# A change to a kernel

A Trainium2 kernel in raw Bass for eight cores. Each change is traced through the code before it is run; then its result is given, and at the end why.

## The inputs

From the reference program:

~~~python
D_MODEL = 2048
BATCH = 4
SEQ = 2048
DEPTH = 1
DEC_BATCH = 128
DEC_SEQ = 8
PAST_LEN = 8192
N_META = 16
HEAD_DIM = 64
ATTN_WIDTH = D_MODEL // 2
CONV_CH = D_MODEL - ATTN_WIDTH
N_HEADS = ATTN_WIDTH // HEAD_DIM
N_KV_HEADS = 4
GQA_GROUP = N_HEADS // N_KV_HEADS
KV_WIDTH = N_KV_HEADS * HEAD_DIM
IN_COLS = ATTN_WIDTH + 2 * KV_WIDTH + 2 * CONV_CH
WINDOW = 128
BLOCK = 128
ROPE_THETA = 500000.0
ROT_DIM = HEAD_DIM // 4
CONV_K = 31
D_FF = 4 * D_MODEL
RMS_EPS = 1e-6
LN_EPS = 1e-5
MASK_VALUE = -1e30
def setup_inputs(seed: int = 0) -> dict:
    key = jax.random.key(seed)
    ks = jax.random.split(key, 20)
    f32 = jnp.float32
    nrm = lambda k, shape, scale: jax.random.normal(k, shape, f32) * scale
    return {
        'x_prompt': nrm(ks[0], (BATCH, SEQ, D_MODEL), 1.0),
        'x_sample': nrm(ks[1], (DEC_BATCH, DEC_SEQ, D_MODEL), 1.0),
        'cache_k': nrm(ks[2], (DEPTH, DEC_BATCH, WINDOW, N_KV_HEADS, HEAD_DIM), 1.0),
        'cache_v': nrm(ks[3], (DEPTH, DEC_BATCH, WINDOW, N_KV_HEADS, HEAD_DIM), 1.0),
        'state_conv': nrm(ks[4], (DEPTH, DEC_BATCH, CONV_K - 1, CONV_CH), 0.5),
        'meta_tokens': nrm(ks[5], (N_META, D_MODEL), 1.0),
        'norm_mix': 1.0 + nrm(ks[6], (DEPTH, D_MODEL), 0.02),
        'w_in': nrm(ks[7], (DEPTH, D_MODEL, IN_COLS), D_MODEL ** -0.5),
        'attn_sinks': nrm(ks[8], (DEPTH, N_HEADS), 0.5),
        'w_dw': nrm(ks[9], (DEPTH, CONV_K, CONV_CH), CONV_K ** -0.5),
        'b_dw': nrm(ks[10], (DEPTH, CONV_CH), 0.02),
        'conv_ln_g': 1.0 + nrm(ks[11], (DEPTH, CONV_CH), 0.02),
        'conv_ln_b': nrm(ks[12], (DEPTH, CONV_CH), 0.02),
        'w_out': nrm(ks[13], (DEPTH, ATTN_WIDTH + CONV_CH, D_MODEL), (ATTN_WIDTH + CONV_CH) ** -0.5),
        'norm_mlp': 1.0 + nrm(ks[14], (DEPTH, D_MODEL), 0.02),
        'w_up': nrm(ks[15], (DEPTH, D_MODEL, D_FF), D_MODEL ** -0.5),
        'w_down': nrm(ks[16], (DEPTH, D_FF, D_MODEL), D_FF ** -0.5),
        'norm_final': 1.0 + nrm(ks[17], (D_MODEL,), 0.02),
    }
~~~

## The kernel

This version passes the check below. Parts that the changes do not touch are left out, as marked.

~~~python
import numpy as np
from contextlib import ExitStack
import concourse.bass as bass
import concourse.mybir as mybir
from concourse.bass_utils import run_bass_kernel_spmd
F32 = mybir.dt.float32
BF16 = mybir.dt.bfloat16
AF = mybir.ActivationFunctionType
ALU = mybir.AluOpType
D = 2048
NCORES = 8
HW = 616
def _a32(x):
    return (x + 31) // 32 * 32
def build_nc():
    nc = bass.Bass("TRN2", target_bir_lowering=False)
    def din(name, shape):
        return nc.dram_tensor(name, shape, F32, kind="ExternalInput").ap()
    def dout(name, shape):
        return nc.dram_tensor(name, shape, F32, kind="ExternalOutput").ap()
    xin = din("xin", [1280, D])
    ckT = din("ckT", [128, 16 * 2 * 128])
# ... lines 23 to 46 left out
    with es:
# ... lines 48 to 50 left out
        def alloc(name, shape, dtype, at=None):
# ... lines 52 to 60 left out
            if at is None:
                cur[0] = off + _a32(nbytes)
            return t
        def sem(name):
            return es.enter_context(nc.semaphore(name))
        xT = alloc("xT", [128, 16, 1280], BF16)
        KT = alloc("KT", [128, 2, 1280], BF16)
# ... lines 68 to 76 left out
        QT = alloc("QT", [128, 2, 9, 512], BF16)
        ATc = alloc("ATc", [128, 8, 1152], BF16)
        AT = alloc("AT", [128, 16, 1152], BF16, at=offs["QT"])
        W = [alloc("W%d" % i, [128, 16, 512], BF16) for i in range(2)]
# ... lines 81 to 112 left out
        UT = [alloc("UT%d" % i, [128, 1056 + HW], BF16, at=offs["gbc"] + i * 3360) for i in range(2)]
        sig = [alloc("sig%d" % i, [128, 416], F32, at=offs["xnb0"] + i * 1664) for i in range(2)]
        diag = [alloc("diag%d" % i, [128, 32, 32], BF16, at=offs["xnb0"] + 3328 + i * 2048) for i in range(2)]
        MT = alloc("MT", [128, 4, 1664], BF16, at=offs["ATc"])
        yb = alloc("yb", [128, 8, 384], BF16, at=offs["xnb0"])
# ... lines 118 to 125 left out
        PB = [es.enter_context(nc.psum_tensor("pb%d" % i, [128, 512], F32)) for i in range(4)]
        sc45 = es.enter_context(nc.psum_tensor("sc45", [128, 1024], F32))
        PB += [sc45[:, 0:512], sc45[:, 512:1024]]
        PB += [es.enter_context(nc.psum_tensor("pb%d" % i, [128, 512], F32)) for i in (6, 7)]
        S4 = sc45[:].rearrange("p (i j) -> p i j", j=256)
        def pbf(i):
            return PB[i][:].bitcast(BF16)[:, 0:512].rearrange("p (j t) -> p j t", j=4)
        def pbh(i):
            return PB[i][:].bitcast(BF16)
        s_pool = sem("s_pool")
        s_ident = sem("s_ident")
# ... lines 137 to 166 left out
        s_qt = sem("s_qt")
        s_qe = sem("s_qe")
        d_kvo = sem("d_kvo")
        s_gb = sem("s_gb")
        s_ga = sem("s_ga")
        s_sig = sem("s_sig")
        s_u = sem("s_u")
        d_hist = [sem("d_hist%d" % i) for i in range(2)]
        d_m = sem("d_m")
        s_diag = sem("s_diag")
        s_cm = sem("s_cm")
        s_y = sem("s_y")
        d_kc = sem("d_kc")
        d_vc = sem("d_vc")
# ... lines 181 to 197 left out
        s_uot = sem("s_uot")
# ... lines 199 to 210 left out
        s_t2 = sem("s_t2")
        s_silu = sem("s_silu")
        d_h = [sem("d_h%d" % i) for i in range(5)]
        s_om = sem("s_om")
        s_oh = sem("s_oh")
        s_um = sem("s_um")
        s_ur = sem("s_ur")
        s_ua = sem("s_ua")
        s_dm = sem("s_dm")
        s_dh = sem("s_dh")
        d_y = sem("d_y")
        wtiles = [("qkv", i) for i in (2, 0, 1)] + [("ab", i) for i in range(4)] + [("oa", 0), ("oa", 1), ("oc", 0), ("oc", 1)]
        for s_ in range(4):
            wtiles += [("up", s_, i) for i in range(4)] + [("down", s_, i) for i in range(4)]
        wcount = []
        tot = [0, 0]
        for t, wt in enumerate(wtiles):
            tot[t % 2] += 0 if t == 0 else 32 if wt[0] == "ab" else 16
            wcount.append(tot[t % 2])
        T_AB, T_OUT, T_MLP = 3, 7, 11
        wlast = [(s_qm, 10), (s_qm, 19), (s_qm, 28)] + [(s_ga, 6 * (i + 1)) for i in range(4)] + \
            [(s_om, 18 * (i + 1)) for i in range(4)]
        for s_ in range(4):
            wlast += [(s_um, 12 * (4 * s_ + i + 1)) for i in range(4)]
            wlast += [(s_dm, 9 * (4 * s_ + i + 1)) for i in range(4)]
        TG = [(96, 480), (480, 864), (864, 1280)]
        qitems = [(ti, b) for ti in (2, 0, 1) for b in range(0 if ti == 2 else 1, 10)]
        nq = len(qitems)
        n_copies = 0
        qc_after = []
        for (ti, b) in qitems:
            n_copies += 1 if ti < 2 else (3 if b in (8, 9) else 2)
            qc_after.append(n_copies)
        n_sums = 0
        ra_after = []
        for (ti, b) in qitems:
            n_sums += 4 if (ti == 2 and b in (8, 9)) else 2
            ra_after.append(n_sums)
        units = [(9, kvh) for kvh in range(4)] + \
            [(qbk, jp, ip) for qbk in range(1, 9) for jp in range(2) for ip in range(2)]
        NU = len(units)
        CP = (1, 2, 0)
        MID = []
        step = [0, 0]
        def half():
            MID.append(("h1" if step[1] == 0 else "h2", step[0], 0))
            step[0], step[1] = (step[0], 1) if step[1] == 0 else (step[0] + 1, 0)
        for c in range(8):
            MID.append(("d", c, 0))
            for tg in range(3):
                MID.append(("g", c, tg))
                half()
                if tg == 1 and c > 0:
                    MID.append(("c", c - 1, 2))
                elif tg == 2 and c > 0:
                    MID.append(("c", c - 1, 0))
                    half()
                MID.append(("v", c, tg))
                half()
            if c > 0:
                MID.append(("c", c - 1, 1))
                half()
            if 0 < c < 7:
                half()
        MID += [("s", 0, 0), ("s", 1, 0)]
        half()
        for fill in ("aa", "a", "a", "2a", "0", "a", "1", "a", "a"):
            for f in fill:
                MID.append(("a", sum(m[0] == "a" for m in MID), 0) if f == "a" else ("c", 7, int(f)))
            half()
        while step[0] < NU + 3:
            half()
        def uporder(s_, ft):
            if s_ == 0 and ft == 0:
                return [(fc, tg) for tg in range(3) for fc in range(4)]
            return [(fc, tg) for fc in range(4) for tg in range(3)]
        def Hview(ut):
            return ut[:, 1056:1664].rearrange("p (s j) -> p s j", j=38)
        def hb(b):
            return h[:, :, b - 1, :]
        LB = [(0, 1), (4, 5), (0, 1)]
        OUT = [(0, b) for b in (1, 2, 3, 4, 5, 6, 7, 9, 8)] + [(dg, b) for dg in range(1, 4) for b in range(1, 10)]
        OUT += [(dg, b) for dg in range(2) for b in range(1, 10)] + [(dg, b) for b in range(1, 10) for dg in (2, 3)]
        OB = [i % 3 if i < 8 else (2, 3, 6, 7)[i % 4] if i < 36 else i % 4 for i in range(72)]
        OP = [max([j for j in range(i) if OB[j] == OB[i]] + [-1]) for i in range(72)]
        LN_PE = {9 + 2 * j: (j // 2, j % 2) for j in range(6)}
        LN_DVE = {13: [("v", 0, 0)], 16: [("v", 1, 0)], 20: [("v", 2, 0)]}
        for j in range(12):
            LN_DVE.setdefault(13 + 2 * j, []).append(("c" if j < 6 else "s", (j % 6) // 2, j % 2))
        def dve_groups(n):
            return (0, 2) if n < 10 else (0,)
        def act_groups(n):
            return (1, 3) if n < 10 else (1, 2, 3)
        def evd_after(n):
            return 2 * (n + 1) if n < 10 else 20 + n - 9
        def eva_after(n):
            return 2 * (n + 1) if n < 10 else 20 + 3 * (n - 9)
        def wwait(e, t):
            e.wait_ge(d_w[t % 2], wcount[t])
        def pe_norm_tr(e, n, xb):
            e.wait_ge(s_xn, n + 1)
            for g in range(4):
                if n >= 1 and g in dve_groups(n - 1):
                    e.wait_ge(s_evd, evd_after(n - 2) + dve_groups(n - 1).index(g) + 1)
                elif n >= 1:
                    e.wait_ge(s_eva, eva_after(n - 2) + act_groups(n - 1).index(g) + 1)
                for j in range(4):
                    c = g * 4 + j
                    ins = e.transpose(pbf(4 + g)[:, j, :], xb[:, c * 128:(c + 1) * 128], ident[:])
                ins.then_inc(s_tr, 1)
# ... lines 321 to 340 left out
                e.wait_ge(s_w0[q], 1)
                for qi in range(2):
                    if q == 0:
                        e.wait_ge(s_evd, 2 * (qi + 1))
                        e.wait_ge(s_eva, 2 * (qi + 1))
                    for kc in range(4 * q, 4 * q + 4):
                        ins = e.matmul(PB[qi][:], xT[:, kc, qi * 128:(qi + 1) * 128], W[0][:, kc, :],
                                       start=(kc == 0), stop=(kc == 15))
                    if q == 3:
                        ins.then_inc(s_qm, 1)
        def pe_qkv_tr(e, qi):
            ti, b = qitems[qi]
            k, k3 = qi % 2, qi % 3
            e.wait_ge(s_ra, ra_after[qi])
            if qi >= 2:
                e.wait_ge(s_qe, qi - 1)
            for i in range(4 if ti < 2 else 2):
                ins = e.transpose(pbf(2 + k)[:, i, :], qb[k3][:, i * 128:(i + 1) * 128], ident[:])
            ins.then_inc(s_qt, 1)
        def pe_gate(e, c, tg):
            t0, t1_ = TG[tg]
            i = 3 * c + tg
            Wt = W[(T_AB + c // 2) % 2]
            wwait(e, T_AB + c // 2)
            if i >= 2:
                e.wait_ge(s_u, i - 1)
            else:
                e.wait_ge(s_qc, qc_after[-1])
                e.wait_ge(s_rm, 2 * nq)
                e.wait_ge(s_qe, nq)
            o = 256 + (c % 2) * 128
            for kc in range(16):
                ins = e.matmul(PB[(2 * i) % 3][:, 0:t1_ - t0], Wt[:, kc, o:o + 128], xT[:, kc, t0:t1_],
                               start=(kc == 0), stop=(kc == 15))
            ins.then_inc(s_gb, 1)
        def pe_value(e, c, tg):
            t0, t1_ = TG[tg]
            i = 3 * c + tg
            Wt = W[(T_AB + c // 2) % 2]
            if i >= 1:
                e.wait_ge(s_sig, i)
            o = (c % 2) * 128
            for kc in range(16):
                ins = e.matmul(PB[(2 * i + 1) % 3][:, 0:t1_ - t0], Wt[:, kc, o:o + 128], xT[:, kc, t0:t1_],
                               start=(kc == 0), stop=(kc == 15))
            ins.then_inc(s_ga, 1)
        def pe_conv(e, c, g):
            bank, dg = PB[3], diag[c % 2]
            e.wait_ge(s_diag, c + 1)
            e.wait_ge(d_m, 256 * (c + 1))
            if 3 * c + CP[g] > 0:
                e.wait_ge(s_y, 3 * c + CP[g])
            else:
                e.wait_ge(s_qe, nq)
            if c == 7:
                e.wait_ge(s_uop, 2)
            for m in range(8):
                for q in range(4):
                    if g < 2:
                        o = g * 512 + 4 * m
                        out, rhs = bank[32 * q:32 * q + 32, 0:512], MT[:, q, o:o + 512]
                    else:
                        out = bank[32 * q:32 * q + 32, 0:128].rearrange("p (s t) -> p s t", t=8)
                        rhs = MT[:, q, 1054:1662].rearrange("p (s j) -> p s j", j=38)[:, :, 4 * m:4 * m + 8]
                    ins = e.matmul(out, dg[:, 4 * m + q, :], rhs, start=(m == 0), stop=(m == 7),
                                   tile_position=(0, 32 * q))
            ins.then_inc(s_cm, 1)
        def pe_scores(e, a):
            qbk = units[a][0]
            if a >= 1:
                e.wait_ge(s_ex, a)
            else:
                e.wait_ge(s_evd, 20)
                e.wait_ge(s_eva, 20)
                e.wait_ge(s_qe, nq)
                e.wait_ge(d_kc, 16)
            if qbk < 9:
                _, jp, ip = units[a]
                for i in range(2):
                    for x in range(2):
                        r = slice(64 * x, 64 * x + 64)
                        ins = e.matmul(S4[:, 2 * x + i, :], QT[r, jp, qbk - 1, (2 * ip + i) * 128:(2 * ip + i) * 128 + 128],
                                       KT[r, jp, (qbk - 1) * 128:(qbk + 1) * 128], start=True, stop=True)
            else:
                kvh = units[a][1]
                jp, h0 = kvh // 2, (kvh % 2) * 64
                for i in range(4):
                    q_i = QT[h0:h0 + 64, jp, 8, i * 128:(i + 1) * 128]
                    e.matmul(S4[:, i, 128:256], q_i, KT[h0:h0 + 64, jp, 1152:1280], start=True, stop=True)
                    for s4 in range(4):
                        ins = e.matmul(S4[32 * s4:32 * s4 + 32, i, 0:128], q_i[:, 32 * s4:32 * s4 + 32],
                                       KcT[h0:h0 + 64, 4 * i + s4, jp, :], start=True, stop=True,
                                       tile_position=(h0, 32 * s4))
            ins.then_inc(s_sc, 1)
        def pe_ptr(e, a):
            pb = Pb[a % 2]
            e.wait_ge(s_ex, a + 1)
            if a >= 1:
                e.wait_ge(s_pe, a)
            for j in range(8 if units[a][0] == 9 else 4):
                ins = e.transpose(pbh(6)[:, j * 128:(j + 1) * 128], pb[:, j % 4, (j // 4) * 128:(j // 4) * 128 + 128],
                                  ident[:])
            ins.then_inc(s_pt, 1)
# ... lines 444 to 463 left out
        def pe_otr(e, a):
            ob = Ob[a % 2][:].rearrange("p i d -> p (i d)")
            e.wait_ge(s_ob, a + 1)
            if a >= 1:
                e.wait_ge(s_at, a)
            for k in range(2):
                ins = e.transpose(pbh(7)[:, 528 + k * 128:656 + k * 128], ob[:, k * 128:(k + 1) * 128], ident[:])
            ins.then_inc(s_ot, 1)
        def pe_step(e, what, n):
            if what == "h1":
                if n < NU:
                    pe_scores(e, n)
            else:
                if 0 <= n - 1 < NU:
                    pe_ptr(e, n - 1)
                if 0 <= n - 3 < NU:
                    pe_otr(e, n - 3)
                if 0 <= n - 2 < NU:
                    pe_values(e, n - 2)
        def pe_states(e, prompt):
            e.wait_ge(s_u, 24)
            if prompt:
                e.wait_ge(s_y, 21)
            n, c0 = (32, 0) if prompt else (128, 32)
            for half_ in range(2):
                for j in range(4):
                    ins = e.transpose(PB[2 * prompt + half_][0:n, j * 128:(j + 1) * 128],
                                      uf[:, half_ * 4 + j, c0:c0 + n], identf[:])
                ins.then_inc(s_uot, 1)
        def pe_ln(e, tg, q):
            if tg == 0:
                e.wait_ge(s_oh, 8)
            elif tg == 1:
                e.wait_ge(s_ex, NU)
            elif q == 0:
                e.wait_ge(s_mean, 1)
            else:
# ... lines 501 to 505 left out
        def pe_out(e, i):
# ... lines 507 to 509 left out
            if i < 2:
                e.wait_ge(s_uos, i + 1)
            elif i == 2:
                e.wait_ge(s_uop, 1)
            if i < 8:
                e.wait_ge(s_at, 4 if b == 9 else 4 + 4 * b)
            elif i == 8:
                e.wait_ge(s_at, NU)
                e.wait_ge(s_pe, NU)
                e.wait_ge(s_y, 24)
            if OP[i] >= 0:
                e.wait_ge(s_oh, OP[i] + 1)
# ... lines 522 to 533 left out
        def pe_up(e, s_, ft, q):
# ... lines 535 to 537 left out
            wwait(e, tile)
            if s_ == 0 and ft == 0:
                e.wait_ge(s_evd, evd_after(9 + 3 * (tg + 1)))
                e.wait_ge(s_eva, eva_after(9 + 3 * (tg + 1)))
# ... lines 542 to 565 left out
        def pe_program(e):
# ... lines 567 to 570 left out
            e.wait_ge(s_ident, 1)
            for i in range(nq + 3):
                if i == 2:
                    pe_qkv_first(e)
                if i < 10:
                    pe_norm_tr(e, i, xnb_a[i % 3])
                if 2 <= i - 1 < nq:
                    pe_qkv_proj(e, i - 1)
                if 0 <= i - 3 < nq:
                    pe_qkv_tr(e, i - 3)
            for what, c, tg in MID:
                if what == "g":
                    pe_gate(e, c, tg)
                elif what == "v":
                    pe_value(e, c, tg)
                elif what == "c":
                    pe_conv(e, c, tg)
                elif what in ("h1", "h2"):
                    pe_step(e, what, c)
                elif what == "s":
                    pe_states(e, c)
                elif what == "a":
                    pe_out(e, c)
            for i in range(8, 72):
# ... lines 595 to 597 left out
                dg, b = OUT[i]
                if i >= 54 and dg == 3 and b >= 3:
                    pe_norm_tr(e, 10 + b - 3, xnb_b[(b - 2) % 3])
            for s_ in range(4):
                for ft in range(4):
                    for q in range(12):
                        pe_up(e, s_, ft, q)
                        if s_ == 0 and ft == 0 and q in (1, 2):
                            pe_norm_tr(e, 16 + q, xnb_b[(7 + q) % 3])
                for dg in range(4):
                    for b in range(1, 10):
                        pe_down(e, s_, dg, b)
        def act_x_block(e, b):
            sc = 2 * b
            e.wait_ge(d_xs[b % 4], 16 * (b // 4 + 1))
            if b >= 3:
                e.wait_ge(s_tr, 4 * (b - 2))
            e.activation(out=xnb_a[b % 3][:], in_=xs[b % 4][:], func=AF.Square, scale=float(1.0 / np.sqrt(D)),
                         accum_out=stat[:, sc:sc + 1]).then_inc(s_sq, 1)
            e.wait_ge(s_sq, b + 1)
            e.activation(out=stat[:, sc + 1:sc + 2], in_=stat[:, sc:sc + 1], func=AF.Sqrt,
                         bias=1e-6).then_inc(s_sqrt, 1)
        def act_sq_part(e, n, blk, dg, scr):
            if n >= 2:
                e.wait_ge(s_sqp, n - 1)
            e.activation(out=scr, in_=h[:, dg, blk - 1, :], func=AF.Square, scale=float(1.0 / np.sqrt(D)),
                         accum_out=sqp[:, 9 * (n // 36) + blk - 1, dg:dg + 1]).then_inc(s_sqp, 1)
        def act_sqrt(e, n, sc):
            e.wait_ge(s_ms, n - 9)
            e.activation(out=stat[:, sc + 1:sc + 2], in_=stat[:, sc:sc + 1], func=AF.Sqrt,
                         bias=1e-6).then_inc(s_sqrt, 1)
        def act_norm_ev(e, n, dst, blk):
            for g in act_groups(n):
                e.wait_ge(s_tr, 4 * n + g + 1)
                e.activation(out=dst[:, g * 4:(g + 1) * 4, blk * 128:(blk + 1) * 128], in_=pbf(4 + g),
                             func=AF.Copy).then_inc(s_eva, 1)
        def act_qkv_copy(e, qi):
            ti, b = qitems[qi]
            k, k3 = qi % 2, qi % 3
            bank = PB[k]
            e.wait_ge(s_qm, qi + 1)
            if qi >= 3:
                e.wait_ge(s_qt, qi - 2)
            if ti < 2:
                e.activation(out=qb[k3][:].rearrange("p (i u d) -> p u i d", u=2, d=64),
                             in_=bank[:].rearrange("p (u i d) -> p u i d", u=2, d=64),
                             func=AF.Copy).then_inc(s_qc, 1)
            else:
                e.activation(out=qb[k3][:, 0:256], in_=bank[:, 0:256], func=AF.Copy).then_inc(s_qc, 1)
                e.activation(out=Vg[:, b, :, 0:64], in_=bank[:, 256:512].rearrange("p (h d) -> p h d", d=64),
                             func=AF.Copy).then_inc(s_qc, 1)
                if b in (8, 9):
                    e.activation(out=kvf[k][:], in_=bank[:], func=AF.Copy).then_inc(s_qc, 1)
        def act_qkv_ev(e, qi):
            ti, b = qitems[qi]
            src = pbf(2 + qi % 2)
            e.wait_ge(s_qt, qi + 1)
            if ti < 2:
                e.wait_ge(s_xn, 10)
                e.wait_ge(s_sq, 10)
            if ti < 2 and b < 9:
                ins = e.activation(out=QT[:, ti, b - 1, :].rearrange("p (i t) -> p i t", i=4), in_=src, func=AF.Copy)
            elif ti < 2:
                ins = e.activation(out=QT[:, ti, 8, :].rearrange("p (s i t) -> p i s t", i=4, t=8),
                                   in_=src.rearrange("p i (s t) -> p i s t", t=8), func=AF.Copy)
            else:
                ins = e.activation(out=KT[:, :, b * 128:(b + 1) * 128], in_=src[:, 0:2, :], func=AF.Copy)
            ins.then_inc(s_qe, 1)
        def act_gate(e, c, tg):
            i = 3 * c + tg
            n = TG[tg][1] - TG[tg][0]
            e.wait_ge(s_gb, i + 1)
            if i >= 2:
                e.wait_ge(s_u, i - 1)
            else:
                e.wait_ge(s_tr, 40)
                e.wait_ge(s_xn, 10)
            e.activation(out=sig[i % 2][:, 0:n], in_=PB[(2 * i) % 3][:, 0:n], func=AF.Tanh,
                         scale=0.5).then_inc(s_sig, 1)
        def act_exp(e, a):
            k = a % 2
# ... lines 679 to 690 left out
        def act_ln(e, tg, q):
            src = yT[:, :, tg * 384:(tg + 1) * 384]
            if tg == 0:
                e.wait_ge(s_y, 24)
                if q == 1:
                    e.wait_ge(d_m, 2048)
            else:
                e.wait_ge(s_lm, 2 * tg + q - 1)
            if q == 0:
                e.activation(out=yb[:], in_=src, func=AF.Copy).then_inc(s_yb, 1)
            else:
                e.activation(out=ysq[:], in_=src, func=AF.Square).then_inc(s_yb, 1)
        def act_mean(e, tg):
            e.wait_ge(s_lm, 2 * tg + 1)
            e.activation(out=mean[tg][:], in_=PB[LB[tg][0]][:, 0:384], func=AF.Identity,
                         scale=1.0 / 1024).then_inc(s_mean, 1)
        def act_rstd(e, tg):
            e.wait_ge(s_var, tg + 1)
            e.activation(out=rstd[tg][:], in_=rstd[tg][:], func=AF.Ln, bias=1e-5).then_inc(s_ln, 1)
            e.wait_ge(s_ln, tg + 1)
            e.activation(out=rstd[tg][:], in_=rstd[tg][:], func=AF.Exp, scale=-0.5).then_inc(s_rstd, 1)
        def act_silu(e, tg, c):
            c0, c1 = tg * 384, (tg + 1) * 384
            e.wait_ge(s_t2, 2 * tg + c // 4 + 1)
            if tg == 0 and c == 0:
                e.wait_ge(s_cm, 24)
            e.activation(out=ATc[:, c, c0:c1], in_=yT[:, c, c0:c1], func=AF.Silu, scale=convp[:, c, 1:2],
                         bias=convp[:, c, 2:3]).then_inc(s_silu, 1)
        def act_program(e):
            for j in range(nq + 6):
                if 0 <= j - 4 < nq:
                    act_qkv_copy(e, j - 4)
                if j == 2:
# ... lines 724 to 726 left out
                    e.activation(out=W[0][:, 8:12, :], in_=wst[2][:], func=AF.Copy).then_inc(s_w0[2], 1)
                elif 4 <= j <= 11:
                    act_norm_ev(e, j - 2, xT, j - 2)
                if j < 10:
                    act_x_block(e, j)
                if 0 <= j - 6 < nq:
                    act_qkv_ev(e, j - 6)
            for what, c, tg in MID:
                if what == "g":
                    act_gate(e, c, tg)
                elif what == "h1" and c < NU:
                    act_exp(e, c)
                elif what == "s" and c == 0:
                    for half_ in range(2):
                        e.wait_ge(s_uot, half_ + 1)
# ... lines 742 to 757 left out
            for i in range(36, 72):
                dg, b = OUT[i]
                e.wait_ge(s_oh, i + 1)
                act_sq_part(e, i - 36, b, dg, sqscr[i % 2][:])
                if dg == 2 and b >= 4:
                    act_norm_ev(e, 10 + b - 4, xT2, b - 4)
                if dg == 3:
# ... lines 765 to 787 left out
        def g4():
            return gbc[:].rearrange("p (d n) -> p d n", d=4)
        def dve_norm(e, n, src, dst, sc, gain):
            rs = stat[:, sc + 1:sc + 2]
            e.wait_ge(s_sqrt, n + 1)
            e.reciprocal(rs, rs).then_inc(s_rc, 1)
            e.wait_ge(s_rc, n + 1)
            e.scalar_tensor_tensor(out=dst, in0=src, scalar=rs, in1=gain, op0=ALU.mult,
                                   op1=ALU.mult).then_inc(s_xn, 1)
        def dve_norm_end(e, blk):
            n = 18 + blk
            rs = stat[:, 41 + 2 * blk:42 + 2 * blk]
            e.wait_ge(s_sqrt, n + 1)
            e.reciprocal(rs, rs).then_inc(s_rc, 1)
            e.wait_ge(s_rc, n + 1)
            e.wait_ge(s_hg, 18 + blk)
            hq = h[:, 3, blk - 1, :]
            e.scalar_tensor_tensor(out=hq, in0=hq, scalar=rs, in1=gbc[:, 1536:2048], op0=ALU.mult,
                                   op1=ALU.mult).then_inc(s_xn, 1)
            hv = h[:, 0:3, blk - 1, :] if blk < 9 else h[:, 2, 8, :]
            e.tensor_scalar(hv, hv, rs, None, op0=ALU.mult).then_inc(s_xn, 1)
        def dve_ms(e, n, blk, sc):
            e.wait_ge(s_sqp, 18 + 2 * blk if n < 19 else 63 + blk)
            e.tensor_reduce(out=stat[:, sc:sc + 1], in_=sqp[:, n - 10, :], op=ALU.add,
                            axis=mybir.AxisListType.X).then_inc(s_ms, 1)
        def dve_norm_ev(e, n, dst, blk):
            for g in dve_groups(n):
                e.wait_ge(s_tr, 4 * n + g + 1)
                e.tensor_copy(dst[:, g * 4:(g + 1) * 4, blk * 128:(blk + 1) * 128], pbf(4 + g)).then_inc(s_evd, 1)
        def dve_rope(e, qi):
            ti, b = qitems[qi]
            k, k3 = qi % 2, qi % 3
            nh = 8 if ti < 2 else 4
            outp = ti == 2 and b in (8, 9)
            psrc = PB[k][:, 0:64 * nh].rearrange("p (h d) -> p h d", d=64)
            r = rt[k][:].rearrange("p a b -> p (a b)").rearrange("p (h a d) -> p h a d", a=2, d=16)[:, 0:nh]
# ... lines 824 to 836 left out
            else:
# ... lines 838 to 840 left out
                for dst in [qb[k3][:, 0:256]] + ([kvf[k][:, 0:256]] if outp else []):
                    dv = dst.rearrange("p (h d) -> p h d", d=64)
                    dsts.append([dv[:, :, 0:8], dv[:, :, 8:16]])
            for do in dsts:
                for j in range(2):
                    e.tensor_tensor(out=do[j], in0=ra[j], in1=rb[j], op=ALU.add).then_inc(s_ra, 1)
        def dve_consts(e):
            e.wait_ge(s_pool, 3)
            e.tensor_copy(ident[:], identf[:]).then_inc(s_ident, 1)
            e.tensor_reduce(out=pat[:], in_=identf[:].rearrange("p (a i) -> p i a", i=32), op=ALU.add,
                            axis=mybir.AxisListType.X).then_inc(s_pat, 1)
            e.wait_ge(s_pat, 1)
            e.tensor_scalar(pat[:], pat[:], 0.5, None, op0=ALU.mult).then_inc(s_pat, 1)
            for q in range(4):
                e.wait_ge(s_gm, q + 1)
                e.tensor_copy(gbc[:, q * 512:(q + 1) * 512], PB[q][:]).then_inc(s_gc, 1)
        def dve_diag(e, c):
            if c == 0:
                e.wait_ge(d_convp, 16)
                e.wait_ge(d_convw, 16)
                e.wait_ge(s_pat, 2)
                e.wait_ge(s_tr, 40)
            if c >= 2:
                e.wait_ge(s_cm, 3 * (c - 1))
            e.tensor_tensor(out=diag[c % 2][:], in0=pat[:].unsqueeze(1).to_broadcast([128, 32, 32]),
                            in1=convw[:, c, :].unsqueeze(2).to_broadcast([128, 32, 32]),
                            op=ALU.mult).then_inc(s_diag, 1)
        def dve_u(e, c, tg):
            t0, t1_ = TG[tg]
            n = t1_ - t0
            i = 3 * c + tg
            ut, sg, ba = UT[c % 2], sig[i % 2], PB[(2 * i + 1) % 3]
            if tg == 0 and c >= 2:
                e.wait_ge(d_m, 256 * (c - 1))
            if tg == 2:
                e.wait_ge(d_hist[c % 2], 16 * (c // 2 + 1))
                hv = Hview(ut)[:, :, 0:30]
                e.tensor_scalar(hv, hv, 2.0, None, op0=ALU.mult)
            e.wait_ge(s_ga, i + 1)
            e.wait_ge(s_sig, i + 1)
            if tg < 2:
                e.scalar_tensor_tensor(out=ut[:, t0 - 96:t1_ - 96], in0=sg[:, 0:n], scalar=1.0, in1=ba[:, 0:n],
                                       op0=ALU.add, op1=ALU.mult).then_inc(s_u, 1)
            else:
                e.scalar_tensor_tensor(out=ut[:, 768:1056], in0=sg[:, 0:288], scalar=1.0, in1=ba[:, 0:288],
                                       op0=ALU.add, op1=ALU.mult)
                e.scalar_tensor_tensor(out=Hview(ut)[:, :, 30:38],
                                       in0=sg[:, 288:416].rearrange("p (s t) -> p s t", t=8), scalar=1.0,
                                       in1=ba[:, 288:416].rearrange("p (s t) -> p s t", t=8),
                                       op0=ALU.add, op1=ALU.mult)
                e.scalar_tensor_tensor(out=uf[:, c, :], in0=sg[:, 256:416], scalar=1.0, in1=ba[:, 256:416],
                                       op0=ALU.add, op1=ALU.mult).then_inc(s_u, 1)
        def dve_y(e, c, g):
            bank, n = PB[3], 512 if g < 2 else 128
            e.wait_ge(s_cm, 3 * c + CP[g] + 1)
            if c == 0 and g == 2:
                e.wait_ge(d_kvo, 34 * 16)
                e.wait_ge(s_qt, nq)
            elif c == 4 and g == 2:
                e.wait_ge(s_sc, 4)
                e.wait_ge(s_pv, 4)
            e.tensor_scalar(yT[:, c, g * 512:g * 512 + n], bank[:, 0:n], convp[:, c, 0:1], None,
                            op0=ALU.add).then_inc(s_y, 1)
        def q22(t):
            return t[:].rearrange("p (x i) -> p x i", x=2)
        def dve_max(e, a):
            qbk = units[a][0]
            k = a % 2
            e.wait_ge(s_sc, a + 1)
            if a == 0:
                e.wait_ge(d_masks, 16)
                e.wait_ge(d_sink, 16)
                e.tensor_scalar(nsnk[:], snk[:], -1.0, None, op0=ALU.mult).then_inc(s_nsk, 1)
                e.wait_ge(s_nsk, 1)
            if qbk < 9:
                if qbk == 1:
                    e.tensor_tensor(out=S4[:, :, 0:128], in0=S4[:, :, 0:128],
                                    in1=masks[:, 0, :].unsqueeze(1).to_broadcast([128, 4, 128]),
                                    op=ALU.add).then_inc(s_mk, 1)
                    e.wait_ge(s_mk, a + 1)
                e.copy_predicated(S4[:, :, 0:128],
                                  masks[:, 1, :].bitcast(mybir.dt.uint16).unsqueeze(1).to_broadcast([128, 4, 128]),
                                  S4[:, :, 128:256]).then_inc(s_mg, 1)
                e.wait_ge(s_mg, a - 3)
                _, jp, ip = units[a]
                sin = S4[:, :, 0:128]
                sk4 = nsnk[:, 8 * jp:8 * jp + 8].rearrange("p (x i) -> p x i", x=2)[:, :, 2 * ip:2 * ip + 2]
            else:
                e.tensor_tensor(out=S4[:, :, :], in0=S4[:, :, :],
                                in1=masks[:, 4:12, :].rearrange("p (i u) j -> p i (u j)", u=2),
                                op=ALU.add).then_inc(s_mk, 1)
                e.wait_ge(s_mk, a + 1)
                kvh = units[a][1]
                sin = S4[:, :, :]
                sk4 = nsnk[:, 16 + kvh:17 + kvh].unsqueeze(2).to_broadcast([128, 2, 2])
            e.tensor_reduce(out=mx[k][:], in_=sin, op=ALU.max, axis=mybir.AxisListType.X).then_inc(s_rx, 1)
            e.wait_ge(s_rx, a + 1)
            if a >= 2:
                e.wait_ge(s_ex, a - 1)
            e.scalar_tensor_tensor(out=q22(negm[k]), in0=q22(mx[k]), scalar=-0.125, in1=sk4, op0=ALU.mult,
# ... lines 941 to 945 left out
        def dve_pt(e, a):
# ... lines 947 to 951 left out
            if units[a][0] == 9:
                e.tensor_copy(pt[:].rearrange("p u i t -> p (u i t)"), pbh(6)).then_inc(s_pe, 1)
                return
            e.tensor_tensor(out=pt[:, 1, :, :], in0=src, in1=masks[:, 2, :].unsqueeze(1).to_broadcast([128, 4, 128]),
                            op=ALU.mult)
# ... lines 957 to 971 left out
        def dve_oev(e, a):
# ... lines 973 to 977 left out
            if qbk < 9:
                _, jp, ip = units[a]
                e.tensor_copy(QT[:, jp, qbk - 1, :].rearrange("p (x i t) -> p x i t", x=2, i=2)[:, :, ip, :],
                              ot.rearrange("p (x t) -> p x t", x=2)).then_inc(s_at, 1)
                return
            kvh = units[a][1]
            jp, ho = kvh // 2, (kvh % 2) * 256
# ... lines 985 to 993 left out
        def dve_step(e, what, n):
            if what == "h1":
                if n < NU:
                    dve_max(e, n)
            else:
                if 0 <= n - 1 < NU:
                    dve_pt(e, n - 1)
                if 0 <= n - 2 < NU:
                    dve_onorm(e, n - 2)
                if 0 <= n - 3 < NU:
                    dve_oev(e, n - 3)
        def dve_var(e, tg):
            e.wait_ge(s_mean, tg + 1)
            e.tensor_tensor(out=rstd[tg][:], in0=mean[tg][:], in1=mean[tg][:], op=ALU.mult).then_inc(s_msq, 1)
            e.wait_ge(s_lm, 2 * tg + 2)
            e.wait_ge(s_msq, tg + 1)
            e.scalar_tensor_tensor(out=rstd[tg][:], in0=PB[LB[tg][1]][:, 0:384], scalar=1.0 / 1024, in1=rstd[tg][:],
                                   op0=ALU.mult, op1=ALU.subtract).then_inc(s_var, 1)
        def dve_center(e, tg, half_):
            yv = yT[:, 4 * half_:4 * half_ + 4, tg * 384:(tg + 1) * 384]
            e.wait_ge(s_mean, tg + 1)
            e.wait_ge(s_yb, 2 * tg + 2)
            e.tensor_tensor(out=yv, in0=yv, in1=mean[tg][:].unsqueeze(1).to_broadcast([128, 4, 384]),
                            op=ALU.subtract).then_inc(s_t1, 1)
        def dve_scale(e, tg, half_):
            yv = yT[:, 4 * half_:4 * half_ + 4, tg * 384:(tg + 1) * 384]
            e.wait_ge(s_t1, 2 * tg + half_ + 1)
            e.wait_ge(s_rstd, tg + 1)
            e.tensor_tensor(out=yv, in0=yv, in1=rstd[tg][:].unsqueeze(1).to_broadcast([128, 4, 384]),
                            op=ALU.mult).then_inc(s_t2, 1)
        def dve_out(e, i):
            dg, b = OUT[i]
            hv = h[:, dg, b - 1, :]
            if i == 0:
                e.wait_ge(d_h[0], 16)
            elif i == 4:
                e.wait_ge(d_h[4], 16)
            elif i < 36 and b == 1:
                e.wait_ge(d_h[dg], 16)
            elif i >= 36:
                e.wait_ge(s_oh, OUT.index((dg, b)) + 1)
            e.wait_ge(s_om, i + 1)
            e.tensor_tensor(out=hv, in0=hv, in1=PB[OB[i]][:], op=ALU.add).then_inc(s_oh, 1)
        def dve_w0(e, q):
            e.wait_ge(d_w0[q], 16)
            e.tensor_copy(W[0][:, 4 * q:4 * q + 4, :], wst[q][:]).then_inc(s_w0[q], 1)
        def dve_program(e):
            dve_consts(e)
            for j in range(nq + 4):
                if 0 <= j - 4 < nq:
                    dve_rope(e, j - 4)
                if j == 2:
# ... lines 1046 to 1048 left out
                    dve_w0(e, 3)
                elif 4 <= j <= 11:
                    dve_norm_ev(e, j - 2, xT, j - 2)
                if j < 10:
                    if j == 0:
                        e.wait_ge(s_gc, 4)
                    dve_norm(e, j, xs[j % 4][:], xnb_a[j % 3][:], 2 * j, gbc[:])
            for what, c, tg in MID:
                if what == "d":
                    dve_diag(e, c)
                elif what == "v":
                    dve_u(e, c, tg)
                elif what == "c":
                    dve_y(e, c, tg)
                elif what in ("h1", "h2"):
                    dve_step(e, what, c)
                elif what == "s" and c == 1:
                    for half_ in range(2):
                        e.wait_ge(s_uot, 3 + half_)
                        e.tensor_scalar(uop[:, half_ * 512:(half_ + 1) * 512], PB[2 + half_][0:32, :], 0.5, None,
                                        op0=ALU.mult).then_inc(s_uop, 1)
                elif what == "a":
                    dve_out(e, c)
            for i in range(8, 72):
                dg, b = OUT[i]
                if i >= 54 and dg == 3 and b >= 4:
                    dve_norm_ev(e, 10 + b - 4, xT2, b - 4)
                dve_out(e, i)
                for what, tg, half_ in LN_DVE.get(i, ()):
                    if what == "v":
                        dve_var(e, tg)
                    elif what == "c":
                        dve_center(e, tg, half_)
                    else:
                        dve_scale(e, tg, half_)
                if i >= 54 and dg == 3:
                    if b >= 2:
                        if b == 2:
                            e.wait_ge(d_gbc, 16)
                        elif b >= 5:
                            e.wait_ge(s_tr, 4 * (10 + b - 4))
                        dve_norm(e, 10 + b - 2, hb(b - 1), xnb_b[(b - 1) % 3][:].rearrange(
# ... lines 1091 to 1095 left out
            for s_ in range(4):
                for n in range(48 * s_, 48 * s_ + 48):
# ... lines 1098 to 1100 left out
                    e.wait_ge(s_ur, n + 1)
                    if n % 48 == 0 and s_ > 0:
                        e.wait_ge(s_dm, 36 * s_)
                    elif n == 0:
                        e.wait_ge(s_om, 72)
                    e.tensor_tensor(out=AT[:, ft * 4 + fc, tg * 384:(tg + 1) * 384], in0=r[:], in1=r[:],
# ... lines 1107 to 1109 left out
                for dg in range(4):
                    for b in range(1, 10):
# ... lines 1112 to 1116 left out
                        e.tensor_tensor(out=hv, in0=hv, in1=PB[6 + i % 2][:], op=ALU.add).then_inc(s_dh, 1)
                        if s_ == 3 and dg == 3:
                            if 2 <= b <= 8:
                                dve_norm_end(e, b - 1)
# ... lines 1121 to 1124 left out
        def pool_load_w(e, t):
# ... lines 1126 to 1128 left out
            if wt[0] == "ab":
                for part, c0 in ((0, 1536 + 256 * wt[1]), (1, 2560 + 256 * wt[1])):
                    e.dma_start(out=W[k][:, :, part * 256:(part + 1) * 256],
                                in_=w_in[:, c0:c0 + 256].rearrange("(kc p) n -> p kc n", p=128)).then_inc(d_w[k], 16)
                return
            if wt[0] in ("oa", "oc"):
                r0 = 0 if wt[0] == "oa" else 1024
                e.dma_start(out=W[k][:].rearrange("p (c u) n -> p c (u n)", u=2),
                            in_=w_out[r0:r0 + 1024, 1024 * wt[1]:1024 * wt[1] + 1024].rearrange(
                                "(c p) n -> p c n", p=128)).then_inc(d_w[k], 16)
                return
            wd, r0, c0 = {"qkv": (w_in, 0, 512 * wt[-1]),
                          "up": (w_up, 0, wt[1] * 2048 + 512 * wt[-1]),
# ... lines 1142 to 1144 left out
        def pool_hist(e, c):
            if c >= 2:
                e.wait_ge(d_m, 256 * (c - 1))
            e.dma_start(out=UT[c % 2][:, 1056:1056 + HW], in_=stT[:, c, :]).then_inc(d_hist[c % 2], 16)
        def pool_gain(e, dg):
            if dg == 0:
                e.wait_ge(d_gbc, 32)
            for b in range(1, 10):
                hv = h[:, dg, b - 1, :]
                e.wait_ge(s_sqp, 36 + 9 * dg + b)
                e.tensor_tensor(out=hv, in0=hv, in1=gbc[:, dg * 512:(dg + 1) * 512], op=ALU.mult).then_inc(s_hg, 1)
        def pool_program(e):
            e.memset(onesf[:], 1.0).then_inc(s_pool, 1)
            e.memset(identf[:], 0.0).then_inc(s_pool, 1)
            e.wait_ge(s_pool, 2)
            e.affine_select(identf[:], identf[:], pattern=[[-1, 128]], compare_op=ALU.not_equal, fill=1.0, base=0,
                            channel_multiplier=1).then_inc(s_pool, 1)
            e.memset(ones[:], 1.0).then_inc(s_pool, 1)
# ... lines 1163 to 1182 left out
            for t in range(7, len(wtiles)):
                pool_load_w(e, t)
                if t >= len(wtiles) - 2:
                    pool_gain(e, t - len(wtiles) + 2)
            pool_gain(e, 2)
        def sp_shift(e, c):
            e.wait_ge(s_u, 3 * c + 3)
            if c >= 1:
                e.wait_ge(s_cm, 3 * c)
            for q in range(4):
                for a_ in range(4):
                    e.dma_start(out=MT[32 * a_:32 * a_ + 32, q, :],
                                in_=UT[c % 2][32 * q:32 * q + 32, 2 + a_:1666 + a_]).then_inc(d_m, 16)
        def sp_h(e, dg, b0, b1, sem_):
            e.dma_start(out=h[:, dg, b0 - 1:b1 - 1, :], in_=xin[b0 * 128:b1 * 128, dg * 512:(dg + 1) * 512].rearrange(
                "(b p) n -> p b n", p=128)).then_inc(sem_, 16)
        def sp_program(e):
            e.dma_start(out=grow[:], in_=gains_d[0:1, :]).then_inc(d_grow, 16)
            e.dma_start(out=xs[0][:], in_=xin[0:128, :]).then_inc(d_xs[0], 16)
            e.dma_start(out=xs[1][:], in_=xin[128:256, :]).then_inc(d_xs[1], 16)
            for b, q in ((None, 0), (None, 1), (None, 2), (2, 3), (3, None)):
                if b is not None:
                    e.dma_start(out=xs[b][:], in_=xin[b * 128:(b + 1) * 128, :]).then_inc(d_xs[b], 16)
                if q is not None:
                    e.dma_start(out=wst[q][:].rearrange("p a b -> p (a b)"), in_=w_kv[q]).then_inc(d_w0[q], 16)
            e.dma_start(out=ropecs[:].rearrange("p a b c -> p (a b c)"), in_=ropecs_d).then_inc(d_rope, 16)
            e.dma_start(out=convp[:].rearrange("p a b -> p (a b)"), in_=convp_d).then_inc(d_convp, 16)
            e.dma_start(out=convw[:].rearrange("p a b -> p (a b)"), in_=convw_d).then_inc(d_convw, 16)
            e.dma_start(out=snk[:], in_=sinks_d).then_inc(d_sink, 16)
            for b in range(4, 10):
                e.wait_ge(s_xn, b - 3)
                e.dma_start(out=xs[b % 4][:], in_=xin[b * 128:(b + 1) * 128, :]).then_inc(d_xs[b % 4], 16)
            e.wait_ge(s_ra, ra_after[8])
            e.dma_start(out=nkp_o, in_=kvf[0][:, 0:256]).then_inc(d_kvo, 16)
            e.dma_start(out=nvp_o, in_=kvf[0][:, 256:512]).then_inc(d_kvo, 16)
            e.wait_ge(s_ra, ra_after[9])
            for s_ in range(16):
                st9 = kvf[1][s_ * 8:(s_ + 1) * 8, :]
                e.dma_start(out=nks_o[s_, 120:128, :], in_=st9[:, 0:256]).then_inc(d_kvo, 16)
                e.dma_start(out=nvs_o[s_, 120:128, :], in_=st9[:, 256:512]).then_inc(d_kvo, 16)
            for c in range(8):
                if c == 7:
                    e.wait_ge(s_ga, 24)
                    sp_h(e, 0, 1, 5, d_h[0])
                    sp_h(e, 0, 5, 10, d_h[4])
                sp_shift(e, c)
            sp_h(e, 1, 1, 10, d_h[1])
            e.wait_ge(s_uos, 2)
            for s_ in range(16):
                e.dma_start(out=ncs_o[s_, 22:30, :], in_=uo[s_ * 8:(s_ + 1) * 8, :]).then_inc(d_ncs, 16)
            e.wait_ge(s_uop, 2)
            e.dma_start(out=ncp_o, in_=uop[:]).then_inc(d_ncp, 16)
            e.wait_ge(s_sc, NU)
            e.wait_ge(s_pv, NU)
            sp_h(e, 2, 1, 10, d_h[2])
            e.wait_ge(s_ot, NU)
            e.wait_ge(d_ncs, 256)
            e.wait_ge(d_ncp, 16)
            sp_h(e, 3, 1, 10, d_h[3])
            e.wait_ge(s_lm, 6)
            e.dma_start(out=gbc[:], in_=gains_d[1].partition_broadcast(128)).then_inc(d_gbc, 16)
            wwait(e, T_MLP + 2)
            e.dma_start(out=nks_o[:, 0:120, :], in_=ck_raw[:, 8:128, :]).then_inc(d_raw, 16)
            wwait(e, T_MLP + 4)
            e.dma_start(out=nvs_o[:, 0:120, :], in_=cv_raw[:, 8:128, :]).then_inc(d_raw, 16)
            wwait(e, T_MLP + 6)
            e.dma_start(out=ncs_o[:, 0:22, :], in_=st_raw[:, 8:30, :]).then_inc(d_raw, 16)
            e.wait_ge(s_xn, 19)
            e.dma_start(out=gbc[:], in_=gains_d[2].partition_broadcast(128)).then_inc(d_gbc, 16)
            for b in range(1, 9):
                e.wait_ge(s_xn, 19 + 2 * b)
                e.dma_start(out=y_o[(b - 1) * 128:b * 128, :].rearrange("p (d n) -> p d n", d=4),
                            in_=hb(b)).then_inc(d_y, 16)
            for q in (3, 2):
                e.wait_ge(s_xn, 39 - q)
                e.dma_start(out=y_o[1024:1152, q * 512:(q + 1) * 512], in_=h[:, q, 8, :]).then_inc(d_y, 16)
            e.wait_ge(d_raw, 48)
            e.wait_ge(d_kvo, 34 * 16)
            e.wait_ge(d_ncs, 256)
            e.wait_ge(d_ncp, 16)
            e.wait_ge(d_y, 176)
        with nc.Block() as block:
            @block.tensor
            def _(e):
                pe_program(e)
            @block.scalar
            def _(e):
                act_program(e)
            @block.vector
            def _(e):
                dve_program(e)
            @block.gpsimd
            def _(e):
                pool_program(e)
            @block.sync
            def _(e):
                sp_program(e)
    return nc
_NC_CACHE = {}
def _consts(hf):
# ... lines 1283 to 1302 left out
    for g in range(4):
        m[:, 4 + 2 * g] = np.where(j > (q % 8), f32(0.0), f32(-1e30))
        m[:, 5 + 2 * g] = np.where(((j // 8) == 4 * g + q // 32) & ((j % 8) <= (q % 8)), f32(0.0), f32(-1e30))
    return ropecs, m.reshape(128, 12 * 128)
def kernel(x_prompt, x_sample, cache_k, cache_v, state_conv, meta_tokens, norm_mix, w_in, attn_sinks,
           w_dw, b_dw, conv_ln_g, conv_ln_b, w_out, norm_mlp, w_up, w_down, norm_final):
# ... lines 1309 to 1324 left out
    rows = np.tile(np.repeat(np.arange(4), 8), 4)
# ... lines 1326 to 1334 left out
    for c in range(NCORES):
# ... lines 1336 to 1351 left out
        sp[:, :, 0:608].reshape(128, 8, 16, 38)[:, :, :, 0:30] = st.reshape(16, 30, 8, 128).transpose(3, 2, 0, 1)
        in_maps.append({
            "xin": xin, "ckT": ckT, "cvK": cvK,
            "ck_raw": np.ascontiguousarray(ck.reshape(16, 128, 256)),
# ... lines 1356 to 1361 left out
    R = res.results
# ... lines 1363 to 1370 left out
    for c in range(NCORES):
# ... lines 1372 to 1381 left out
        ncs[0, 16 * c:16 * (c + 1)] = r["ncs"]
    return (y_prompt, y_sample, nkp, nvp, ncp, nks, nvs, ncs)
~~~

## The check

Each version is built for the chip and then run in the instruction-level simulator with its race detector on. The run must end, and the outputs must be finite and agree with the reference within bounds. A version can fail by a data race, a semaphore race, a deadlock, NaN or inf, wrong values, a read of memory that it has not written, or a refusal by the build. The simulator fills memory that was never written with NaN and refuses most reads of bytes that still belong to an earlier tile. The race detector takes semaphore waits and drains, with what follows from them, as order. Queue order serves between TensorE's matmuls and transposes, except in the row-tile case below; on another engine it does not order a compute instruction's write after an earlier compute instruction's read, whatever the distance. It also counts as data races, when nothing orders them, two engines on one PSUM bank and 32-partition quadrant, reads included; two matmuls from different row tiles of one tiling mode into one bank and quadrant; and two Pool instructions in which different Q7 cores both read or both write the same 16 partitions, the cores being counted from each operand's start partition. A wait on an engine's compute instruction covers its earlier compute instructions. Most reads of SBUF or PSUM bytes last written under another tensor's name are refused, padding included.

## Change 1, to the kernel above

~~~diff
--- before.py
+++ after.py
@@ -249,7 +249,11 @@
         units = [(9, kvh) for kvh in range(4)] + \
             [(qbk, jp, ip) for qbk in range(1, 9) for jp in range(2) for ip in range(2)]
         NU = len(units)
-        CP = (1, 2, 0)
+        def CB(c, g):
+            if c == 7:
+                return PB[(3, 3, 3)[g]]
+            return PB[3] if g < 2 else PB[2 * (3 * c + 5) % 3]
+        CP = (0, 1, 2)
         MID = []
         step = [0, 0]
         def half():
@@ -260,9 +264,7 @@
             for tg in range(3):
                 MID.append(("g", c, tg))
                 half()
-                if tg == 1 and c > 0:
-                    MID.append(("c", c - 1, 2))
-                elif tg == 2 and c > 0:
+                if tg == 2 and c > 0:
                     MID.append(("c", c - 1, 0))
                     half()
                 MID.append(("v", c, tg))
@@ -270,11 +272,11 @@
             if c > 0:
                 MID.append(("c", c - 1, 1))
                 half()
-            if 0 < c < 7:
+                MID.append(("c", c - 1, 2))
+                if c == 7:
+                    MID += [("s", 0, 0), ("s", 1, 0)]
                 half()
-        MID += [("s", 0, 0), ("s", 1, 0)]
-        half()
-        for fill in ("aa", "a", "a", "2a", "0", "a", "1", "a", "a"):
+        for fill in ("aa", "a", "a", "a", "a0", "a", "1", "2a", ""):
             for f in fill:
                 MID.append(("a", sum(m[0] == "a" for m in MID), 0) if f == "a" else ("c", 7, int(f)))
             half()
@@ -379,20 +381,27 @@
             Wt = W[(T_AB + c // 2) % 2]
             if i >= 1:
                 e.wait_ge(s_sig, i)
+            if tg == 0 and c >= 2:
+                e.wait_ge(s_y, 3 * c - 3)
             o = (c % 2) * 128
             for kc in range(16):
                 ins = e.matmul(PB[(2 * i + 1) % 3][:, 0:t1_ - t0], Wt[:, kc, o:o + 128], xT[:, kc, t0:t1_],
                                start=(kc == 0), stop=(kc == 15))
             ins.then_inc(s_ga, 1)
         def pe_conv(e, c, g):
-            bank, dg = PB[3], diag[c % 2]
+            bank, dg = CB(c, g), diag[c % 2]
             e.wait_ge(s_diag, c + 1)
             e.wait_ge(d_m, 256 * (c + 1))
-            if 3 * c + CP[g] > 0:
-                e.wait_ge(s_y, 3 * c + CP[g])
-            else:
-                e.wait_ge(s_qe, nq)
-            if c == 7:
+            if c < 7:
+                if g == 2:
+                    e.wait_ge(s_sig, 3 * c + 6)
+                    e.wait_ge(s_y, 3 * c)
+                elif 3 * c + g > 0:
+                    e.wait_ge(s_y, 3 * c + g)
+                else:
+                    e.wait_ge(s_qe, nq)
+            else:
+                e.wait_ge(s_y, 21 + g)
                 e.wait_ge(s_uop, 2)
             for m in range(8):
                 for q in range(4):
@@ -891,12 +900,12 @@
                 e.scalar_tensor_tensor(out=uf[:, c, :], in0=sg[:, 256:416], scalar=1.0, in1=ba[:, 256:416],
                                        op0=ALU.add, op1=ALU.mult).then_inc(s_u, 1)
         def dve_y(e, c, g):
-            bank, n = PB[3], 512 if g < 2 else 128
-            e.wait_ge(s_cm, 3 * c + CP[g] + 1)
-            if c == 0 and g == 2:
+            bank, n = CB(c, g), 512 if g < 2 else 128
+            e.wait_ge(s_cm, 3 * c + g + 1)
+            if c == 0 and g == 0:
                 e.wait_ge(d_kvo, 34 * 16)
                 e.wait_ge(s_qt, nq)
-            elif c == 4 and g == 2:
+            elif c == 4 and g == 0:
                 e.wait_ge(s_sc, 4)
                 e.wait_ge(s_pv, 4)
             e.tensor_scalar(yT[:, c, g * 512:g * 512 + n], bank[:, 0:n], convp[:, c, 0:1], None,
@@ -1221,11 +1230,10 @@
                 e.dma_start(out=nks_o[s_, 120:128, :], in_=st9[:, 0:256]).then_inc(d_kvo, 16)
                 e.dma_start(out=nvs_o[s_, 120:128, :], in_=st9[:, 256:512]).then_inc(d_kvo, 16)
             for c in range(8):
-                if c == 7:
-                    e.wait_ge(s_ga, 24)
-                    sp_h(e, 0, 1, 5, d_h[0])
-                    sp_h(e, 0, 5, 10, d_h[4])
                 sp_shift(e, c)
+            e.wait_ge(s_ga, 24)
+            sp_h(e, 0, 1, 5, d_h[0])
+            sp_h(e, 0, 5, 10, d_h[4])
             sp_h(e, 1, 1, 10, d_h[1])
             e.wait_ge(s_uos, 2)
             for s_ in range(16):
~~~

### Trace

1. Hunks in order.
 - `CB(c, g)` added: chunk 7 uses PB[3]; chunks 0..6 use PB[3] for groups 0 and 1, and `PB[2 * (3 * c + 5) % 3]` for group 2. `CP` becomes the identity.
 - MID: group 2 moves from before `("v", c, 1)` to after group 1. The two "s" entries move directly behind `("c", 6, 2)`, and the fill list is reordered.
 - `pe_value` gains `s_y >= 3c-3` for tg 0 and c >= 2.
 - `pe_conv` takes the bank from CB and has new waits on s_sig and s_y.
 - `dve_y` takes the bank from CB, waits `s_cm >= 3c+g+1`, and has its special waits moved to group 0.
 - SP: the h[0] loads move behind the last `sp_shift`.

2. Bank value. `%` and `*` bind equally from the left, so the index is (2*(3c+5)) % 3 = (6c+10) % 3 = 1 for every c. Group 2 of chunks 0..6 therefore sits in PB[1]. Gate and value banks by i = 3c+tg are: tg 0, gate 0 and value 1; tg 1, gate 2 and value 0; tg 2, gate 1 and value 2. PB[1] is thus shared with the gate of (c, 2) and the value of (c, 0).

3. Does conv group 2 overwrite a gate still being read? `("c", c-1, 2)` is issued after gate and value of (c, 2). For conv chunk 0 the previous user of PB[1] is gate i = 5, read by ACT, whose tanh raises s_sig to 6. The line `e.wait_ge(s_sig, 3 * c + 6)` gives 6 for chunk 0 and 24 for chunk 6, where the gate is i = 23. The earlier value user of PB[1], i = 3, was read by dve_u before s_u = 4, and gate 5 waits `s_u >= 4`. Those two users are covered.

4. Does the next value overwrite the conv result before DVE reads it? After conv (0, 2) in the c = 1 pass, the next PE write to PB[1] in the gate/value stream is value (2, 0), i = 6. Its new wait is `s_y >= 3`, which means all three groups of chunk 0. At c = 4 it is 9, chunks 0..2, the last of which was issued in the c = 3 pass. At c = 7 it is 18, chunks 0..5. At c = 1 no conv has yet been issued. This reuse is ordered.

5. PB[3] with order 0, 1, 2. Conv (c, 0) waits `s_y >= 3c` and conv (c, 1) waits `s_y >= 3c+1`. At chunk 0 group 0 it waits on s_qe, as the first group did before. `dve_y` waits s_cm of 3c+1, 3c+2 and 3c+3, matching the PE order. Chunk 7 waits s_y of 21, 22 and 23, plus `s_uop >= 2`, which covers DVE's read of PB[3] from the states. PB[3] closes.

6. The end of the c = 7 pass is a new neighbourhood. MID now reads `("c", 6, 1)`, a half, `("c", 6, 2)`, `("s", 0, 0)`, `("s", 1, 0)`, a half. `pe_states` is unchanged:
 `e.wait_ge(s_u, 24)`, then `if prompt: e.wait_ge(s_y, 21)`, and it writes `PB[2 * prompt + half_][0:n, ...]`.
 For prompt = 0 the banks are PB[0] and PB[1], with n = 128, so all four quadrants. Who last used PB[1]? Conv (6, 2), by step 2, issued immediately before on the same PE queue. Its reader is `dve_y(6, 2)`, which waits `s_cm >= 21` and then reads `bank[:, 0:128]` of PB[1].

7. Is that read ordered before the transposes of `pe_states(0)`, half 1? The only wait is `s_u >= 24`, signalled by dve_u(7, 2). In DVE's MID order that is `("v", 7, 2)`, which precedes `("c", 6, 1)` and `("c", 6, 2)`, so s_u = 24 says nothing about dve_y(6, 2). The preceding conv (6, 2) waits `s_y >= 18` and `s_sig >= 24`; the first covers only chunks 0..5. No half, hence no attention wait, stands between `("c", 6, 2)` and `("s", 0, 0)`. Within `pe_states(0)` half 0 goes to PB[0] with no further wait. The wait on `s_y >= 21` belongs to prompt = 1 and comes after the PB[1] write.
 DVE cannot start reading until s_cm reaches 21, at the end of conv (6, 2), and PE is free to begin its transposes at that same point. The eight transposes overwrite all 512 columns of PB[1], including the 128 holding the conv sums. This is an unordered TensorE write against a VectorE read of the same bytes. The Trainium skill's page on PSUM says that a TensorE write and a VectorE read on one bank and quadrant collide, and that semaphores must guard by bank.

8. Could the ACT side provide the order? ACT's "s" entry waits s_uot, raised by the transposes themselves, so it comes after the write. DVE's own queue places dve_y(6, 2) after dve_step of the half before it; nothing there signals PE ahead of the states. The previous layout kept group 2 in PB[3], where the prompt-only wait sufficed; here the bank moved and the wait did not.

9. PB[0] in the same call: its last users are gate i = 21 (bank 42 % 3 = 0) and value i = 22 (bank 45 % 3 = 0). The latter's DVE read is dve_u(7, 1), s_u = 23, so `s_u >= 24` covers it. PB[2] for prompt = 1 was value 23, also covered by 24. PB[3] is covered by s_y 21. Only PB[1] is open.

10. Deadlock check. Fill strings hold 2+1+1+1+1+1+0+1+0 = 8 "a" entries, and conv 7 appears as 0, 1, 2 on both PE and DVE. The c loop uses 6 + 7*9 = 69 halves, the same total as before once the moved "s" half is counted. pe_out 6 (b = 7) needs `s_at >= 32`, met by dve_oev(31) at step 34 second half, the half after fill entry 0; index 6 is in fill entry 5. SP's shift 7 needs s_u 24 and s_cm 21, neither of which depends on the h[0] loads. No cycle is seen among printed lines.

11. SP move: h[0] loads keep `s_ga >= 24` and now follow the waits of shift 7, so their order only strengthens. The left-out parts of alloc do not bear on the finding. The moved `dve_y` waits at chunks 0 and 4 now sit on group 0, which is the first yT write of each.

12. Weighing: the main-stream reuse of PB[1] is guarded, but `pe_states(0)` writes PB[1] with no wait on dve_y(6, 2). No printed wait orders these accesses on any schedule, so the race detector should report it. Finite wrong values in yT chunk 6 could follow, but the race is met first. The forecast is a data race on PSUM bank 1.

Verdict before the run: it fails with a data race (chance of passing: 4 in 100).

### Result

The version failed with a data race.

~~~text
PsumBankConflict: PSUM bank conflict (core 0): DVE READ(pb1) and the earlier PE WRITE(pb1) both use PSUM bank 1, partitions 0-31, and nothing orders them: the earlier instruction is PE instruction #2866 and engine DVE is only synchronized with PE instructions through #2858.
Prior Instruction I-3578 :  PE Matmult out=[dt.float32@pb1_set+384:[[512, 128], [1, 128]]] in=[dt.float32@identf_68_set:[[128, 128], [1, 128]], dt.float32@uf_46_set+1152:[[1280, 128], [1, 128]]] start_tensor_calc=True stop_tensor_calc=True is_transpose=True tile_size=(128, 128) tile_position=(0, 0)  update:S[s_uot]++1
Current Instruction I-13903 : DVE TensorScalarPtr out=[dt.float32@yT_94_set+7936:[[9216, 128], [1, 128]]] in=[dt.float32@pb1_set:[[512, 128], [1, 128]], dt.float32@convp_73_set+18:[[24, 128], [1, 1]]] op0=AluOpType.add reverse0=False op1=AluOpType.bypass reverse1=False apply_transpose=False is_tensor_scalar_addr=False is_scalar_tensor_tensor=False is_tensor_tensor_scan=False negate_second_output=False  update:S[s_y]++1
~~~

## Trying a fix

Steps 6 and 7 found this. PE #2866 is a `pe_states(0)` half-1 transpose raising `s_uot`; the DVE read of `pb1` is `dve_y(6, 2)`, yT column 7936 = 6*1152+1024. PE needs `s_y >= 21` for both values of `prompt`, so the condition goes.

~~~diff
--- before.py
+++ after.py
@@ -492,6 +492,5 @@
         def pe_states(e, prompt):
             e.wait_ge(s_u, 24)
-            if prompt:
-                e.wait_ge(s_y, 21)
+            e.wait_ge(s_y, 21)
             n, c0 = (32, 0) if prompt else (128, 32)
             for half_ in range(2):
~~~

The 21st `s_y` increment is `dve_y(6, 2)` itself, so both halves of `pe_states(0)` follow its read of PB[1]. Its conv is already issued on PE, and `pe_states(1)` made the same wait directly afterwards, so no cycle arises. PB[0] is covered by `s_u >= 24`, and later PB[1] writes by `s_uos`. The remaining risk is a hidden fault in the reordered fills or in left-out lines. Chance of passing: 90 in 100.

The patched version passed the check.

The run confirms that `e.wait_ge(s_y, 21)` without its condition orders `dve_y(6, 2)` before the second half's writes; the patched version was not run on a chip. It cures the fault. The wait stands earlier than the fault requires: the first half of `pe_states(0)` writes PB[0], already guarded by `s_u >= 24`, and needs no order against that read. A wait inside the half loop, before half 1, would order the same accesses; that form was not run. The change stays whole.

## Why change 1 failed

The deciding rule is the Trainium skill's PSUM page: a TensorE write and a VectorE read on one bank and quadrant collide, and the hardware does not arbitrate. A chip is therefore exposed too, and the transposes can also overwrite sums still to be read; not run there. Before the change every conv used PB[3], which the wait under `if prompt:` guarded before the prompt states wrote it.

The trace in hindsight. The forecast was right. Steps 6 and 7 decided it, naming bank, writer, reader and the missing wait. One sentence of step 7 is false: "The eight transposes overwrite all 512 columns of PB[1]". `pe_states(0)` puts the four of its first half in PB[0], and only the four of its second half fill PB[1]; the finding does not depend on the count.

To carry over. When a PSUM result moves to another bank, list every later writer of that bank, also in unchanged helpers such as `pe_states`, and check that each is ordered after the moved result's reader, by its own wait or through an earlier one. Check also that the moved write is ordered after the bank's earlier readers.
